# A change to a kernel

A Trainium2 kernel in Tile. Each change is traced through the code before it is run; then its result is given, and at the end why.

## The inputs

From the reference program:

~~~python
D_MODEL = 2048
BATCH = 1
SEQ = 256
DEPTH = 2
N_A_LAYERS = DEPTH // 2
N_B_LAYERS = DEPTH - N_A_LAYERS
CHUNK = 128
A_WIDTH = D_MODEL
A_GROUPS = 8
A_GROUP_DIM = A_WIDTH // A_GROUPS
HEAD_DIM = 64
N_Q_HEADS = D_MODEL // HEAD_DIM
N_KV_HEADS = 4
Q_PER_KV = N_Q_HEADS // N_KV_HEADS
WINDOW = 128
ROPE_THETA = 10000.0
D_FF = 4 * D_MODEL
LN_EPS = 1e-5
DEEPNORM_ALPHA = (2.0 * DEPTH) ** 0.25
DEEPNORM_BETA = (8.0 * DEPTH) ** -0.25
kernel_name = "yoco_sgu_swa_sink_deepnorm_trunk"
_drawn_inputs = setup_inputs
def setup_inputs(seed: int = 0) -> dict:
    key = jax.random.key(seed)
    ks = jax.random.split(key, 20)
    f32 = jnp.float32
    def nrm(k, shape, scale):
        return jax.random.normal(k, shape, f32) * scale
    x = jax.random.normal(ks[0], (BATCH, SEQ, D_MODEL), f32)
    a_w_in = nrm(ks[1], (N_A_LAYERS, D_MODEL, 2 * A_WIDTH), D_MODEL ** -0.5)
    a_b_in = nrm(ks[2], (N_A_LAYERS, 2 * A_WIDTH), 0.02)
    a_ln_v_g = 1.0 + nrm(ks[3], (N_A_LAYERS, A_WIDTH), 0.02)
    a_ln_v_b = nrm(ks[4], (N_A_LAYERS, A_WIDTH), 0.02)
    a_w_s = nrm(ks[5], (N_A_LAYERS, A_GROUPS, CHUNK, CHUNK), CHUNK ** -0.5)
    a_b_s = 1.0 + nrm(ks[6], (N_A_LAYERS, A_GROUPS, CHUNK), 0.1)
    a_w_out = nrm(ks[7], (N_A_LAYERS, A_WIDTH, D_MODEL), DEEPNORM_BETA * A_WIDTH ** -0.5)
    w_k = nrm(ks[8], (D_MODEL, N_KV_HEADS * HEAD_DIM), D_MODEL ** -0.5)
    w_v = nrm(ks[9], (D_MODEL, N_KV_HEADS * HEAD_DIM), DEEPNORM_BETA * D_MODEL ** -0.5)
    kv_w = jnp.concatenate([w_k, w_v], axis=-1)
    kv_b = nrm(ks[10], (2 * N_KV_HEADS * HEAD_DIM,), 0.02)
    b_w_q = nrm(ks[11], (N_B_LAYERS, D_MODEL, N_Q_HEADS * HEAD_DIM), D_MODEL ** -0.5)
    b_b_q = nrm(ks[12], (N_B_LAYERS, N_Q_HEADS * HEAD_DIM), 0.02)
    b_sinks = nrm(ks[13], (N_B_LAYERS, N_Q_HEADS), 1.0)
    b_w_o = nrm(ks[14], (N_B_LAYERS, N_Q_HEADS * HEAD_DIM, D_MODEL),
                DEEPNORM_BETA * (N_Q_HEADS * HEAD_DIM) ** -0.5)
    mlp_w_up = nrm(ks[15], (DEPTH, D_MODEL, D_FF), DEEPNORM_BETA * D_MODEL ** -0.5)
    mlp_w_down = nrm(ks[16], (DEPTH, D_FF, D_MODEL), DEEPNORM_BETA * D_FF ** -0.5)
    ln_g = 1.0 + nrm(ks[17], (DEPTH, 2, D_MODEL), 0.02)
    ln_b = nrm(ks[18], (DEPTH, 2, D_MODEL), 0.02)
    return {"x": x, "a_w_in": a_w_in, "a_b_in": a_b_in, "a_ln_v_g": a_ln_v_g,
            "a_ln_v_b": a_ln_v_b, "a_w_s": a_w_s, "a_b_s": a_b_s, "a_w_out": a_w_out,
            "kv_w": kv_w, "kv_b": kv_b, "b_w_q": b_w_q, "b_b_q": b_b_q,
            "b_sinks": b_sinks, "b_w_o": b_w_o, "mlp_w_up": mlp_w_up,
            "mlp_w_down": mlp_w_down, "ln_g": ln_g, "ln_b": ln_b}
def setup_inputs(seed=0):
    import zlib
    import numpy as np
    out = dict(_drawn_inputs(seed))
    spreads = {}
    factors = {'a_b_in': 8.0,
     'a_ln_v_g': 31.234,
     'a_ln_v_b': 31.882,
     'kv_b': 7.821,
     'b_b_q': 64.0,
     'b_sinks': 8.0,
     'a_b_s': 3.63,
     'b_w_q': 2.919}
    for name, (base, spread) in spreads.items():
        noise = np.random.default_rng([zlib.crc32(name.encode()), seed]).standard_normal(out[name].shape)
        drawn = base * np.exp(spread * noise) if base else spread * noise
        out[name] = __import__('jax').numpy.asarray(drawn.astype(out[name].dtype))
    for name, factor in factors.items():
        out[name] = (out[name] * factor).astype(out[name].dtype)
    return out
~~~

## The kernel

This version passes the check below. Parts that the changes do not touch are left out, as marked.

~~~python
from contextlib import ExitStack
from functools import partial
import numpy as np
import concourse.bass as bass
import concourse.tile as tile
from concourse import mybir
from concourse._compat import with_exitstack
from concourse.masks import make_identity
F32 = mybir.dt.float32
F32R = mybir.dt.float32r
AF = mybir.ActivationFunctionType
ALU = mybir.AluOpType
AX = mybir.AxisListType
P = 128
S = 256
NT = S // P
D = 2048
NK = D // P
DFF = 4 * D
CHUNKS = ((1024, 1),) * 6 + ((2048, 0),)
HD = 64
NQH = D // HD
NKV = 4
QPK = NQH // NKV
NG = 8
ALPHA = 4.0 ** 0.25
EPS = 1e-5
NEG = -3.0e38
TILE = 1024
RAW = 4
SLOTS = 5
EXTRA_SLOTS = 4
STATIONARY = (0, 5, 4, 7, 6, 2, 3)
HELD = (0, 1, 2, 4)
POOL_EVERY = 2
SCORES = (3, 5, 7)
FLIPS = (7, 9, 11)
VALUES = (9, 11, 13)
TAIL_LEAD = 6
TAIL_TURNS = (11, 12, 13, 13)
HEAD_LEAD = 8
HEAD_TURNS = (5, 7, 7, 8)
KV_TURNS = (4, 5, 6, 7)
class Weights:
    def __init__(self, tc, pool, wide, tiles, homes, operands):
        self.tc, self.nc, self.pool, self.wide = tc, tc.nc, pool, wide
        self.tiles, self.homes, self.operands = tiles, homes, operands
        self.others, self.by_pool = [], ()
        self.later = []
        self.borrowed, self.borrowed_from = [], 0
        self.raw, self.parts, self.held = {}, {}, []
        self.n_raw = self.n_split = self.n_used = 0
        self.free = {"w": SLOTS, "extra": 0}
        self.free_raw = {"w": RAW, "wide": 4}
        self.pair = None
        self.extra, self.extra_end = None, 0
        self.in_order = False
    def lend(self, pool, end):
        self.extra, self.extra_end = pool, end
        self.free["extra"] = EXTRA_SLOTS
    def borrow(self, tile, first):
        self.borrowed, self.borrowed_from = [(tile[:, i, 0], tile[:, i, 1]) for i in range(4)], first
    def _place(self, n):
        if n >= self.borrowed_from and self.borrowed:
            return "borrowed", *self.borrowed.pop(0)
        for kind, pool, bufs in (("extra", self.extra, EXTRA_SLOTS), ("w", self.pool, SLOTS)):
            left = self.extra_end - n
            if self.free[kind] and (0 < left <= EXTRA_SLOTS or left > 2 * EXTRA_SLOTS
                                    if kind == "extra" else not 0 < left <= EXTRA_SLOTS):
                self.free[kind] -= 1
                return kind, *(pool.tile([P, TILE], F32R, tag=f"w_{part}", bufs=bufs, name=f"w_{part}")
                               for part in ("hi", "lo"))
        return None
    def ahead(self, n_split=None):
        nc = self.nc
        n_split = len(self.operands) if n_split is None else n_split
        while self.n_split < min(n_split, len(self.operands)):
            place = self._place(self.n_split)
            if place is None:
                break
            kind, hi, lo = place
            at, plus, ended = self.operands[self.n_split]
            self.load(max(at, plus or 0) + 1)
            raw = self.raw[at]
            if plus is not None:
                nc.vector.tensor_tensor(out=raw, in0=raw, in1=self.raw[plus], op=ALU.add)
            for s in self.pieces(self.n_split):
                nc.scalar.copy(out=hi[:, s], in_=raw[:, s])
                engine = nc.gpsimd if self.n_split in self.by_pool else nc.vector
                sub = engine.tensor_tensor(out=lo[:, s], in0=raw[:, s], in1=hi[:, s].bitcast(F32),
                                           op=ALU.subtract)
                if self.in_order:
                    self.tc.keep_in_program_order(sub)
            for n in ended:
                self.raw.pop(n)
                self.free_raw[self.homes[n]] += 1
            self.parts[self.n_split] = (hi, lo, kind)
            self.n_split += 1
    def pieces(self, n):
        return [slice(0, TILE // 2), slice(TILE // 2, TILE)] if n == 0 else [slice(0, TILE)]
    def load(self, n):
        while self.n_raw < min(n, len(self.tiles)):
            home = self.homes[self.n_raw]
            if not self.free_raw[home]:
                break
            if home == "wide" and self.pair is None and self.free_raw[home] < 2:
                break
            self.free_raw[home] -= 1
            if home == "w":
                raw = self.pool.tile([P, TILE], F32, tag="w_raw", bufs=RAW, name="w_raw")
            elif self.pair is None:
                self.pair = self.wide.tile([P, 2, TILE], F32, tag="wide", name="w_wide")
                raw = self.pair[:, 0]
            else:
                raw, self.pair = self.pair[:, 1], None
            for s in self.pieces(self.n_raw):
                self.dma(raw[:, s], self.tiles[self.n_raw][:, s])
            self.raw[self.n_raw] = raw
            self.n_raw += 1
            if self.others:
                self.dma(*self.others.pop(0))
    def dma(self, out, in_):
        self.tc.keep_in_program_order(self.nc.sync.dma_start(out=out, in_=in_))
    def get(self, ahead=None):
        n = self.n_used
        self.n_used += 1
        self.ahead(None if ahead is None else n + 1 + ahead)
        self.load(len(self.tiles))
        for stages in self.later:
            stages.pop(0)()
        self.later[:] = [stages for stages in self.later if stages]
        hi, lo, kind = self.parts.pop(n)
        self.held.append(kind)
        return hi, lo
    def release(self):
        kind = self.held.pop(0)
        if kind != "borrowed":
            self.free[kind] += 1
@with_exitstack
def trunk(ctx: ExitStack, tc: tile.TileContext, t, out):
    nc = tc.nc
    const = ctx.enter_context(tc.tile_pool(name="const", bufs=1))
    wpool = ctx.enter_context(tc.tile_pool(name="wpool", bufs=1))
    big = ctx.enter_context(tc.tile_pool(name="big", bufs=1))
    bc = ctx.enter_context(tc.tile_pool(name="bc", bufs=2))
    work = ctx.enter_context(tc.tile_pool(name="work", bufs=2))
    small = ctx.enter_context(tc.tile_pool(name="small", bufs=2))
    psum = ctx.enter_context(tc.tile_pool(name="psum", bufs=2, space=bass.MemoryType.PSUM))
    tiles, homes, operands = [], [], []
    ends = {}
    def add_tiles(new):
        for w in new:
            tiles.append(w)
            homes.append("w")
            operands.append((len(tiles) - 1, None, (len(tiles) - 1,)))
    def add_strassen(new, home):
        r = len(tiles)
        tiles.extend(new)
        homes.extend([home] * 4)
        operands.extend([(r, None, ()), (r, r + 1, ()), (r + 1, r + 2, (r + 1,)), (r + 2, None, ()),
                         (r, r + 2, (r + 2,)), (r + 3, None, ()), (r, r + 3, (r, r + 3))])
    def tiles_of(name):
        w = t[name]
        return [w[i] for i in range(w.shape[0])]
    for name in ("win_v", "win_u", "wout", "mlp0", "kv", "wq", "wo", "mlp1"):
        if name.startswith("mlp"):
            up, down = tiles_of("up" + name[3:]), tiles_of("down" + name[3:])
            for width, rounds in CHUNKS:
                n_up, n_down = width * D // (P * TILE), width // 256
                add_tiles(up[:n_up])
                del up[:n_up]
                for n in range(rounds):
                    for g in range(width // 512):
                        add_strassen(down[:4], ("w", "wide")[g % 2])
                        del down[:4]
                for n in range(2 * rounds, 4):
                    add_tiles(down[:n_down])
                    del down[:n_down]
        else:
            some = tiles_of(name)
            if name == "wo":
                some = some[0:6] + some[8:14] + some[6:8] + some[14:]
            add_tiles(some)
        ends[name] = len(operands)
    weights = Weights(tc, wpool, bc, tiles, homes, operands)
    weights.by_pool = range(ends["kv"] + 4, ends["wq"], POOL_EVERY)
    ident = const.tile([P, P], F32, name="ident")
    make_identity(nc, ident)
    half = const.tile([P, 1], F32, name="half")
    nc.gpsimd.memset(half, -0.5)
    warm = const.tile([P, 1], F32, name="warm")
    nc.scalar.activation(out=warm, in_=half, func=AF.Gelu)
    zeros = work.tile([P, 512], F32, tag="part", name="zeros")
    nc.vector.memset(zeros, 0.0)
    for n in range(2):
        ps = psum.tile([P, 512], F32, tag="aux", name="ps_w")
        nc.tensor.matmul(out=ps, lhsT=zeros[:, 0:P], rhs=zeros, start=True, stop=True)
    def load_wide(name):
        c = bc.tile([P, D], F32, tag="wide", name=f"b_{name}")
        for s in (slice(0, D // 2), slice(D // 2, D)):
            weights.others.append((c[:, s], t[name][:, s].partition_broadcast(P)))
        return c
    def split(dst_hi, dst_lo, src):
        nc.scalar.copy(out=dst_hi, in_=src)
        nc.vector.tensor_tensor(out=dst_lo, in0=src, in1=dst_hi.bitcast(F32), op=ALU.subtract)
    def by_halves(x):
        return lambda k, part, tok: x[:, k, part * S + tok * P:part * S + (tok + 1) * P]
    def by_pairs(x):
        return lambda k, part, tok: x[:, k // 2, part, k % 2 * NT + tok, :]
    def row_steps(stat, apart=False, nk=NK):
        if apart:
            ps = [psum.tile([P, 512], F32, tag="mm", name="ps_r") for tok in range(NT)]
        else:
            both = psum.tile([P, NT, 512], F32, tag="mm", name="ps_r")
            ps = [both[:, tok, :] for tok in range(NT)]
        def step(i, tok, hi, lo):
            for j in range(2):
                k = 2 * i + j
                wh, wl = hi[:, j * 512:(j + 1) * 512], lo[:, j * 512:(j + 1) * 512]
                xh, xl = (stat(k, part, tok) for part in range(2))
                first, last = k == 0, k == nk - 1
                nc.tensor.matmul(out=ps[tok], lhsT=xh, rhs=wh, start=first, stop=False)
                nc.tensor.matmul(out=ps[tok], lhsT=xh, rhs=wl, start=False, stop=False)
                nc.tensor.matmul(out=ps[tok], lhsT=xl, rhs=wh, start=False, stop=last)
        return ps, [partial(step, i) for i in range(nk // 2)]
    def rows_product(stat, nk=NK):
        ps, steps = row_steps(stat, nk=nk)
        for i, step in enumerate(steps):
            hi, lo = weights.get()
            for tok in range(NT):
                step(tok, hi, lo)
            weights.release()
        return ps
    def col_steps(stat, merged=False):
        ps = psum.tile([P, 2, 2 * S], F32, tag="mm", name="ps_c")
        def step(i, tok, hi, lo):
            for j in range(4):
                k = 4 * i + j
                for b in range(2):
                    w = slice(j * 256 + b * P, j * 256 + (b + 1) * P)
                    first, last = k == 0, k == NK - 1
                    def high():
                        if tok is not None:
                            part, x = (a.rearrange("p (h t) -> p h t", h=2)[:, :, tok * P:(tok + 1) * P]
                                       for a in (ps[:, b, :], stat[:, k, :]))
                            nc.tensor.matmul(out=part, lhsT=hi[:, w], rhs=x,
                                             start=first and tok == 0, stop=last and tok == 1)
                        elif merged:
                            for h in range(2):
                                nc.tensor.matmul(out=ps[:, b, 0:S], lhsT=hi[:, w],
                                                 rhs=stat[:, k, h * S:(h + 1) * S],
                                                 start=first and h == 0, stop=last and h == 1)
                        else:
                            nc.tensor.matmul(out=ps[:, b, :], lhsT=hi[:, w], rhs=stat[:, k, :],
                                             start=first, stop=last)
                    def low():
                        if tok != 0:
                            nc.tensor.matmul(out=ps[:, b, 0:S], lhsT=lo[:, w], rhs=stat[:, k, 0:S],
                                             start=False, stop=False)
                    for half in ((low, high) if last else (high, low)):
                        half()
        return ps, [partial(step, i) for i in range(NK // 4)]
    def cols_product(stat, fillers=None, merged=False):
        ps, steps = col_steps(stat, merged)
        for i, step in enumerate(steps):
            hi, lo = weights.get()
            step(None, hi, lo)
            weights.release()
            if fillers is not None:
                fillers()
        return ps
    turns = []
    def skewed(steps, lead, done=None, turn_at=()):
        held = []
        for i in range(len(steps) + lead):
# ... lines 276 to 289 left out
    def gather_halves(ps, bias=None):
        part = work.tile([P, 2, S], F32, tag="part", name="part")
        if bias is None:
            nc.scalar.copy(out=part, in_=ps[:, :, S:])
        else:
            for b in range(2):
                nc.scalar.activation(out=part[:, b, :], in_=ps[:, b, S:], func=AF.Identity,
                                     bias=bias[:, b:b + 1])
        full = work.tile([P, 2, S], F32, tag="full", name="full")
        nc.vector.tensor_tensor(out=full, in0=ps[:, :, 0:S], in1=part, op=ALU.add)
        return full
    def stats_tile():
        return small.tile([P, NT, 4, 6], F32, tag="stats", name="stats")
    def moments(stats, tok):
        mv = small.tile([P, 2], F32, tag="mv", bufs=4, name="mv")
        nc.vector.bn_aggr(out=mv, in_=stats[:, tok])
        ve = small.tile([P, 1], F32, tag="ve", bufs=4, name="ve")
        nc.vector.tensor_scalar(out=ve, in0=mv[:, 1:2], scalar1=EPS, scalar2=None, op0=ALU.add)
        rstd = small.tile([P, 1], F32, tag="rstd", bufs=4, name="rstd")
        nc.gpsimd.tensor_tensor(out=rstd, in0=ve, in1=half, op=ALU.pow)
        return mv[:, 0:1], rstd
    def norm_rows(acc, stats, g, b, tok, done):
        mu, rstd = moments(stats, tok)
        shift = small.tile([P, 1], F32, tag="shift", bufs=4, name="shift")
# ... lines 314 to 329 left out
    def norm_transposed(acc, stats, g, b, xT, tok):
        def turn(q):
            pt = psum.tile([P, 4, P], F32, tag="aux", name="pt")
            for k in range(4):
                kk = slice((4 * q + k) * P, (4 * q + k + 1) * P)
                nc.tensor.transpose(out=pt[:, k, :], in_=acc[:, tok, kk], identity=ident)
            kk = slice(4 * q, 4 * q + 4)
            split(xT[:, kk, tok * P:(tok + 1) * P], xT[:, kk, S + tok * P:S + (tok + 1) * P], pt)
        norm_rows(acc, stats, g, b, tok, lambda q: turns.append(partial(turn, q)))
    def residual(acc, ps, n, stats, scale, toks=range(NT)):
        s = slice(n * 512, (n + 1) * 512)
        for tok in toks:
            nc.vector.scalar_tensor_tensor(out=acc[:, tok, s], in0=acc[:, tok, s], scalar=scale,
                                           in1=ps[tok], op0=ALU.mult, op1=ALU.add)
            if stats is not None:
                nc.vector.bn_stats(out=stats[:, tok, n, :], in_=acc[:, tok, s])
    def last_rows(x, stat, stats, scale, norm, norm_turns=True):
        ps, steps = row_steps(by_halves(stat), apart=True)
        def done(tok):
            weights.in_order = True
            residual(x, ps, 3, stats, scale, [tok])
            norm(tok)
        skewed(steps, TAIL_LEAD, done, TAIL_TURNS if norm_turns else ())
    def borrow(tag, first):
        if first < len(operands):
            weights.borrow(big.tile([P, 4, 2, TILE], F32R, tag=tag, name="lent"), first)
    def strassen_round(hT, groups, n, held, first, scale):
        own = {3: (0, 1, ALU.subtract), 5: (0, 0, ALU.add), 6: (1, 0, ALU.add)}
        def evict(o, bank):
            if o in own:
                tok, c, op = own[o]
                a = x[:, tok, (n + c) * 512:(n + c + 1) * 512]
                nc.vector.scalar_tensor_tensor(out=a, in0=a, scalar=scale, in1=bank,
                                               op0=ALU.mult, op1=op)
            elif first:
                nc.scalar.copy(out=held[:, HELD.index(o), :], in_=bank)
            else:
                a = held[:, HELD.index(o), :]
                nc.vector.tensor_tensor(out=a, in0=bank, in1=a, op=ALU.add)
        tiles = [psum.tile([P, 2, 512], F32, tag=tag, name="ps_s")
                 for tag in ("mm", "aux", "aux", "mm")]
        banks = [tiles[o // 2][:, o % 2, :] for o in range(7)]
        for g in range(groups):
            for o, a in enumerate(STATIONARY):
                hi, lo = weights.get()
                for j in range(2):
                    k = 2 * g + j
                    wh, wl = hi[:, j * 512:(j + 1) * 512], lo[:, j * 512:(j + 1) * 512]
                    xh, xl = hT[:, k, 0, a, :], hT[:, k, 1, a, :]
                    start, stop = k == 0, k == 2 * groups - 1
                    nc.tensor.matmul(out=banks[o], lhsT=xh, rhs=wh, start=start, stop=False)
                    nc.tensor.matmul(out=banks[o], lhsT=xh, rhs=wl, start=False, stop=False)
                    nc.tensor.matmul(out=banks[o], lhsT=xl, rhs=wh, start=False, stop=stop)
                weights.release()
                if g == groups - 1:
                    evict(o, banks[o])
        if scale != 1.0:
            a = x[:, 1, (n + 1) * 512:(n + 2) * 512]
            nc.scalar.mul(out=a, in_=a, mul=scale)
    def strassen_end(n, held):
        m1, m5, m7, m6 = (held[:, i, :] for i in range(4))
        (x11, x12), (x21, x22) = ([x[:, tok, (n + c) * 512:(n + c + 1) * 512] for c in range(2)]
                                  for tok in range(NT))
        for out, a, b, op in ((m6, m6, m1, ALU.subtract), (x11, x11, m1, ALU.add),
                              (x21, x21, m6, ALU.subtract), (x21, x21, m7, ALU.add),
                              (m5, m6, m5, ALU.subtract), (x12, x12, m5, ALU.add),
                              (x22, x22, m5, ALU.add), (x22, x22, m7, ALU.subtract)):
            yield partial(nc.vector.tensor_tensor, out=out, in0=a, in1=b, op=op)
    def mlp(x, xT, extra, norm, loads, tags, end):
        stats = stats_tile()
        x_tag, h_tag = tags
        helds, ends = {}, []
        for fc, (width, rounds) in enumerate(CHUNKS):
            last = fc == len(CHUNKS) - 1
            def act(c, ps):
                part = work.tile([P, 2, S], F32, tag="part", name="part")
                nc.scalar.copy(out=part, in_=ps[:, :, S:])
                full = work.tile([P, 2, S], F32, tag="full", name="full")
                def square():
                    nc.vector.tensor_tensor(out=full, in0=ps[:, :, 0:S], in1=part, op=ALU.add)
                    if rounds:
                        nc.scalar.activation(out=full, in_=full, func=AF.Relu)
                        nc.scalar.activation(out=full, in_=full, func=AF.Square)
                    else:
                        nc.vector.scalar_tensor_tensor(out=full, in0=full, scalar=0.0, in1=full,
                                                       op0=ALU.max, op1=ALU.mult)
                def keep():
                    if not rounds:
                        split(hT[:, 2 * c:2 * c + 2, 0:S], hT[:, 2 * c:2 * c + 2, S:], full)
                        return
                    a = full.rearrange("p b (t q) -> p (b t) q", t=NT)
                    b = work.tile([P, 4, P], F32, tag="part", name="sums")
                    nc.vector.tensor_tensor(out=b[:, 0:2], in0=a[:, 0:4:3],
                                            in1=a[:, 1:2].to_broadcast([P, 2, P]), op=ALU.subtract)
                    nc.vector.tensor_tensor(out=b[:, 2], in0=a[:, 0], in1=b[:, 1], op=ALU.add)
                    nc.vector.tensor_tensor(out=b[:, 3], in0=b[:, 2], in1=a[:, 2], op=ALU.subtract)
                    split(hT[:, c, 0, 0:4], hT[:, c, 1, 0:4], a)
                    split(hT[:, c, 0, 4:8], hT[:, c, 1, 4:8], b)
                weights.later.append([square, keep])
            c0 = 0
            if last:
                loads()
            if fc == 0:
                c0 = HEAD_LEAD // 4
                heads = [col_steps(xT) for _ in range(c0)]
                skewed([f for _, steps in heads for f in steps], HEAD_LEAD, turn_at=HEAD_TURNS)
            shape = [P, width // 256, 2, 8, P] if rounds else [P, NK, 2 * S]
            hT = big.tile(shape, F32R, tag=h_tag, name="hT")
            stat = by_pairs(hT) if rounds else by_halves(hT)
            scale = ALPHA if fc == 0 else 1.0
            with tc.manual_schedule(engines={mybir.EngineType.DVE, mybir.EngineType.Activation}):
                if fc == 0:
                    for c in range(c0):
                        act(c, heads[c][0])
                for c in range(c0, width // 256):
                    act(c, cols_product(xT))
                    if ends:
                        ends.pop(0)()
                    if c == 2:
                        weights.in_order = False
                if last:
                    borrow(x_tag, end)
                for n in range(0, 2 * rounds, 2):
                    first = n not in helds
                    if first:
                        helds[n] = extra.tile([P, 4, 512], F32, tag=f"held{n}", name="held")
                    strassen_round(hT, width // 512, n, helds[n], first, scale)
                for n in [n for n in helds if not any(n < 2 * r for _, r in CHUNKS[fc + 1:])]:
                    ends += strassen_end(n, helds.pop(n))
                for n in range(2 * rounds, 3 if last else 4):
                    residual(x, rows_product(stat, width // P), n, stats if last else None, scale)
            if last:
                last_rows(x, hT, stats, scale, partial(norm, stats, hT), end < len(operands))
    cos = const.tile([P, S], F32, name="cos")
    sin = const.tile([P, S], F32, name="sin")
    bk = const.tile([P, 2], F32, name="bk")
    bq = const.tile([P, NK], F32, name="bq")
    bvv = const.tile([P, NKV * HD], F32, name="bvv")
    sink = const.tile([P, NQH], F32, name="sink")
    mask = const.tile([P, 2 * P], F32, name="mask")
# ... lines 470 to 474 left out
    x = big.tile([P, NT, D], F32, tag="xa", name="x")
    xT = big.tile([P, NK, 2 * S], F32R, tag="A", name="xT")
    with tc.tile_pool(name="gating", bufs=1) as gp:
        raw = gp.tile([P, NK, S], F32, tag="uT", name="raw")
# ... lines 479 to 486 left out
        bv = gp.tile([P, NK, S], F32, tag="uT", name="bv").rearrange("p k s -> p (k s)")
# ... lines 488 to 490 left out
        bs = gp.tile([P, NG * P], F32, name="bs")
        wsT = gp.tile([P, NG, P], F32, name="wsT")
        lnv_g = bc.tile([P, D], F32, tag="wide", name="lnv_g")
        lnv_b = bc.tile([P, D], F32, tag="wide", name="lnv_b")
        bu = gp.tile([P, NK], F32, name="bu")
# ... lines 496 to 507 left out
        v = gp.tile([P, NT, D], F32, name="v")
        vstats = stats_tile()
        for n in range(4):
# ... lines 511 to 515 left out
            for tok in range(NT):
                tmp = work.tile([P, 512], F32, tag="part", name="tmp")
# ... lines 518 to 520 left out
        def norm_v():
            for tok in range(NT):
                mu, rstd = moments(vstats, tok)
                for q in range(4):
                    s = slice(q * 512, (q + 1) * 512)
                    nc.vector.scalar_tensor_tensor(out=v[:, tok, s], in0=v[:, tok, s], scalar=mu,
                                                   in1=lnv_g[:, s], op0=ALU.subtract, op1=ALU.mult)
                    nc.vector.scalar_tensor_tensor(out=v[:, tok, s], in0=v[:, tok, s], scalar=rstd,
                                                   in1=lnv_b[:, s], op0=ALU.mult, op1=ALU.add)
        uT = gp.tile([P, NK, S], F32, tag="uT", name="uT")
        yT = big.tile([P, NK, 2 * S], F32R, tag="B", name="yT")
        def gate(g):
            ps = psum.tile([P, 2, NT, P], F32, tag="aux", name="ps_g")
# ... lines 534 to 538 left out
            sg = work.tile([P, 2 * NT, P], F32, tag="part", name="sg")
# ... lines 540 to 542 left out
            y = work.tile([P, 2, S], F32, tag="full", name="y")
# ... lines 544 to 559 left out
    stats = stats_tile()
    g0, b0 = load_wide("ln_g00"), load_wide("ln_b00")
    with tc.tile_pool(name="extra0", bufs=1) as extra:
# ... lines 563 to 567 left out
        kept = []
        def norm(stats, hT, tok):
            kept[2:] = [hT]
            norm_transposed(x, stats, *kept, tok)
# ... lines 572 to 574 left out
    with tc.tile_pool(name="attn", bufs=2) as attn:
        def rope(full, scale):
            swap = attn.tile([P, 2, S], F32, tag="swap", name="swap")
# ... lines 578 to 592 left out
        psk, steps = col_steps(xT)
        psv = psum.tile([P, NT, 512], F32, tag="mm", name="ps_v")
        def v_step(i, tok, hi, lo):
            for j in range(4):
                k = 4 * i + j
                wh, wl = hi[:, j * 256:(j + 1) * 256], lo[:, j * 256:(j + 1) * 256]
                o = psv[:, tok, 0:256]
                xh = xT[:, k, tok * P:(tok + 1) * P]
                xl = xT[:, k, S + tok * P:S + (tok + 1) * P]
                first, last = k == 0, k == NK - 1
                nc.tensor.matmul(out=o, lhsT=xh, rhs=wh, start=first, stop=False)
                nc.tensor.matmul(out=o, lhsT=xh, rhs=wl, start=False, stop=False)
                nc.tensor.matmul(out=o, lhsT=xl, rhs=wh, start=False, stop=last)
        skewed(steps + [partial(v_step, i) for i in range(NK // 4)], HEAD_LEAD, turn_at=KV_TURNS)
        weights.in_order = False
        kr = rope(gather_halves(psk, bk), 1.0)
        kT = attn.tile([P, 2, NKV, S], F32R, bufs=1, name="kT")
# ... lines 610 to 617 left out
        vv = work.tile([P, NT, NKV, HD], F32, tag="full", name="vv")
        nc.vector.tensor_tensor(out=vv.rearrange("p n g d -> p n (g d)"), in0=psv[:, :, 0:256],
                                in1=bvv.unsqueeze(1).to_broadcast([P, NT, NKV * HD]), op=ALU.add)
        vp = attn.tile([P, NT, NKV, 2 * HD], F32R, bufs=1, name="vp")
        split(vp[:, :, :, 0:HD], vp[:, :, :, HD:], vv)
        oT = big.tile([P, NK, 2 * S], F32R, tag="B", name="oT")
        def attention(g, qT):
            units = [(0, 0, 8, 1), (1, 0, 4, 2), (1, 4, 4, 2)]
            st = {}
            def scores(u):
                n, h0, nh, nb = units[u]
                sc = psum.tile([P, 1024], F32, tag="aux", name="sc")
# ... lines 630 to 636 left out
                p = attn.tile([P, nh, w], F32, tag="p", bufs=3, name="p")
# ... lines 638 to 641 left out
                top = small.tile([P, nh], F32, tag="top", bufs=3, name="top")
# ... lines 643 to 645 left out
                es = small.tile([P, nh], F32, tag="es", bufs=3, name="es")
# ... lines 647 to 649 left out
                den = small.tile([P, nh], F32, tag="den", bufs=3, name="den")
# ... lines 651 to 654 left out
                rinv = small.tile([P, nh], F32, tag="rinv", bufs=3, name="rinv")
# ... lines 656 to 660 left out
            def flip(u):
                n, h0, nh, nb = units[u]
                p = st["p", u]
                ps = psum.tile([P, 8, P], F32, tag="aux", name="ps_p")
                for i in range(nh):
                    for b in range(nb):
                        nc.tensor.transpose(out=ps[:, i * nb + b, :], in_=p[:, i, b * P:(b + 1) * P],
                                            identity=ident)
                pT = bc.tile([P, 2, 8, P], F32R, tag="wide", name="pT")
                split(pT[:, 0], pT[:, 1], ps)
                st["pT", u] = pT
            def values(u):
# ... lines 673 to 675 left out
                ps = psum.tile([P, 2, 512], F32, tag="aux", name="ps_o")
# ... lines 677 to 682 left out
                part = work.tile([P, 512], F32, tag="part", name="part_o")
                o = work.tile([P, 512], F32, tag="full", name="o")
# ... lines 685 to 695 left out
        steps = []
        slot = 0
        def do_steps():
            nonlocal slot
            slot += 1
            for at, step in sorted((s for s in steps if s[0] <= slot), key=lambda s: s[0]):
                step()
            steps[:] = [s for s in steps if s[0] > slot]
        for g in range(NKV):
            qT = attn.tile([P, QPK, S], F32R, tag="qT", bufs=1, name="qT")
            for c in range(2):
                ps = cols_product(xT, do_steps, merged=True)
                q = work.tile([P, 2, S], F32, tag="full", name="q")
# ... lines 709 to 721 left out
        stats = stats_tile()
        both = [row_steps(by_halves(oT)) for _ in range(2)]
        for n, tiles in ((0, range(6)), (1, range(6)), (0, range(6, 8)), (1, range(6, 8))):
# ... lines 725 to 733 left out
    extra = ctx.enter_context(tc.tile_pool(name="extra1", bufs=1))
# ... lines 735 to 738 left out
    wide = []
    def norm_out(stats, hT, tok):
        def store(q):
            s = slice(q * 512, (q + 1) * 512)
            nc.sync.dma_start(out=out[tok * P:(tok + 1) * P, s], in_=x[:, tok, s])
        norm_rows(x, stats, *wide, tok, store)
    mlp(x, oT, extra, norm_out, lambda: wide.extend((load_wide("ln_g11"), load_wide("ln_b11"))),
        ("B", "A"), ends["mlp1"])
def row_tiles(w):
    k, n = w.shape
    return w.reshape(k // 256, 2, P, n // 512, 512).transpose(3, 0, 2, 1, 4).reshape(-1, P, TILE)
def col_tiles(w):
    k, n = w.shape
    return w.reshape(k // 512, 4, P, n // 256, 256).transpose(3, 0, 2, 1, 4).reshape(-1, P, TILE)
def strassen_tiles(w):
    b = w.reshape(-1, 2, 2, P, 2, 512).transpose(0, 2, 4, 3, 1, 5).reshape(-1, 4, P, TILE)
    return b[:, [0, 1, 3, 2]].reshape(-1, P, TILE)
def down_tiles(w):
    parts, at = [], 0
    for width, rounds in CHUNKS:
        rows = w[at:at + width]
        at += width
        parts += [strassen_tiles(rows[:, n * 1024:(n + 1) * 1024]) for n in range(rounds)]
        if rounds < 2:
            parts.append(row_tiles(rows[:, rounds * 1024:]))
    return np.concatenate(parts)
def by_partition(v):
    return v.reshape(-1, P).T
def tables():
    f32 = np.float32
    freq = f32(10000.0) ** (-np.arange(0, HD, 2, dtype=f32) / f32(HD))
    ang = np.arange(S, dtype=f32)[:, None] * freq[None, :]
    cos, sin = np.cos(ang).T, np.sin(ang).T
    return np.concatenate([cos] * 4).astype(f32), np.concatenate([-sin, sin] * 2).astype(f32)
def layout(i):
    a = {k: np.asarray(v) for k, v in i.items()}
# ... lines 775 to 797 left out
def kernel(**inputs):
    import concourse.bacc as bacc
    from concourse.bass_utils import run_bass_kernel_spmd
    arrays = layout(inputs)
    nc = bacc.Bacc("TRN2", target_bir_lowering=False, num_devices=1)
    t = {k: nc.dram_tensor(f"in_{k}", v.shape, mybir.dt.from_np(v.dtype), kind="ExternalInput").ap()
         for k, v in arrays.items()}
    out = nc.dram_tensor("out", (S, D), F32, kind="ExternalOutput").ap()
    with tile.TileContext(nc) as tc:
        trunk(tc, t, out)
    r = run_bass_kernel_spmd(nc, [{f"in_{k}": v for k, v in arrays.items()}], core_ids=[0])
    return r.results[0]["out"].reshape(1, S, D)
~~~

## The check

Each version is built for the chip and then run in the instruction-level simulator with its race detector on. The run must end, and the outputs must be finite and agree with the reference within bounds. A version can fail by a data race, a semaphore race, a deadlock, NaN or inf, wrong values, a read of memory that it has not written, or a refusal by the build. The simulator fills memory that was never written with NaN and refuses most reads of bytes that still belong to an earlier tile. Tile gives a tile its slot at its first write; tiles of one tag take their slots in the order in which the code first writes them, while other ready work may be reordered; a deadlock over slots is found when the kernel is built.

## Change 1, to the kernel above

~~~diff
--- before.py
+++ after.py
@@ -30,8 +30,8 @@
 RAW = 4
 SLOTS = 5
 EXTRA_SLOTS = 4
-STATIONARY = (0, 5, 4, 7, 6, 2, 3)
-HELD = (0, 1, 2, 4)
+STATIONARY = (0, 7, 5, 4, 6, 2, 3)
+HELD = (0, 2, 3, 4)
 POOL_EVERY = 2
 SCORES = (3, 5, 7)
 FLIPS = (7, 9, 11)
@@ -41,6 +41,20 @@
 HEAD_LEAD = 8
 HEAD_TURNS = (5, 7, 7, 8)
 KV_TURNS = (4, 5, 6, 7)
+def down_steps(groups, rounds):
+    plain = [("plain", (n, i)) for n in range(2 * rounds, 4) for i in range(2 * groups)]
+    if not rounds:
+        return plain
+    steps = []
+    for part in (range(4), range(4, 7)):
+        steps += [("strassen", (g, o)) for g in range(groups) for o in part]
+    every = -(-len(steps) // len(plain))
+    out = []
+    for i, step in enumerate(steps):
+        out.append(step)
+        if (i + 1) % every == 0 and plain:
+            out.append(plain.pop(0))
+    return out + plain
 class Weights:
     def __init__(self, tc, pool, wide, tiles, homes, operands):
         self.tc, self.nc, self.pool, self.wide = tc, tc.nc, pool, wide
@@ -79,13 +93,14 @@
             if place is None:
                 break
             kind, hi, lo = place
-            at, plus, ended = self.operands[self.n_split]
-            self.load(max(at, plus or 0) + 1)
+            at, add, ended = self.operands[self.n_split]
+            self.load(max((at,) + (add or ())) + 1)
             raw = self.raw[at]
-            if plus is not None:
-                nc.vector.tensor_tensor(out=raw, in0=raw, in1=self.raw[plus], op=ALU.add)
             for s in self.pieces(self.n_split):
                 nc.scalar.copy(out=hi[:, s], in_=raw[:, s])
+                if add is not None:
+                    into, plus = (self.raw[n] for n in add)
+                    nc.vector.tensor_tensor(out=into, in0=into, in1=plus, op=ALU.add)
                 engine = nc.gpsimd if self.n_split in self.by_pool else nc.vector
                 sub = engine.tensor_tensor(out=lo[:, s], in0=raw[:, s], in1=hi[:, s].bitcast(F32),
                                            op=ALU.subtract)
@@ -153,12 +168,26 @@
             tiles.append(w)
             homes.append("w")
             operands.append((len(tiles) - 1, None, (len(tiles) - 1,)))
-    def add_strassen(new, home):
-        r = len(tiles)
-        tiles.extend(new)
-        homes.extend([home] * 4)
-        operands.extend([(r, None, ()), (r, r + 1, ()), (r + 1, r + 2, (r + 1,)), (r + 2, None, ()),
-                         (r, r + 2, (r + 2,)), (r + 3, None, ()), (r, r + 3, (r, r + 3))])
+    def add_down(width, rounds, down):
+        groups = width // 512
+        at = {}
+        for kind, i in down_steps(groups, rounds):
+            if kind == "plain":
+                add_tiles([down.pop(0)])
+                continue
+            g, o = i
+            for name in {0: ("B11",), 1: ("B22", "B12"), 5: ("B21",)}.get(o, ()):
+                at[g, name] = len(tiles)
+                tiles.append(down.pop(0))
+                homes.append("wide" if name in ("B11", "B12") else "w")
+            b11, b12, b22, b21 = (at.get((g, name)) for name in ("B11", "B12", "B22", "B21"))
+            operands.append([(b11, None, ()),
+                             (b22, (b11, b12), ()),
+                             (b11, (b12, b22), ()),
+                             (b12, (b11, b22), (b12, b22)),
+                             (b11, None, ()),
+                             (b21, (b11, b21), (b21,)),
+                             (b11, None, (b11,))][o])
     def tiles_of(name):
         w = t[name]
         return [w[i] for i in range(w.shape[0])]
@@ -166,16 +195,10 @@
         if name.startswith("mlp"):
             up, down = tiles_of("up" + name[3:]), tiles_of("down" + name[3:])
             for width, rounds in CHUNKS:
-                n_up, n_down = width * D // (P * TILE), width // 256
+                n_up = width * D // (P * TILE)
                 add_tiles(up[:n_up])
                 del up[:n_up]
-                for n in range(rounds):
-                    for g in range(width // 512):
-                        add_strassen(down[:4], ("w", "wide")[g % 2])
-                        del down[:4]
-                for n in range(2 * rounds, 4):
-                    add_tiles(down[:n_down])
-                    del down[:n_down]
+                add_down(width, rounds, down)
         else:
             some = tiles_of(name)
             if name == "wo":
@@ -200,9 +223,13 @@
         for s in (slice(0, D // 2), slice(D // 2, D)):
             weights.others.append((c[:, s], t[name][:, s].partition_broadcast(P)))
         return c
+    def high(dst_hi, src):
+        nc.scalar.copy(out=dst_hi, in_=src)
+    def low(dst_lo, src, dst_hi):
+        nc.vector.tensor_tensor(out=dst_lo, in0=src, in1=dst_hi.bitcast(F32), op=ALU.subtract)
     def split(dst_hi, dst_lo, src):
-        nc.scalar.copy(out=dst_hi, in_=src)
-        nc.vector.tensor_tensor(out=dst_lo, in0=src, in1=dst_hi.bitcast(F32), op=ALU.subtract)
+        high(dst_hi, src)
+        low(dst_lo, src, dst_hi)
     def by_halves(x):
         return lambda k, part, tok: x[:, k, part * S + tok * P:part * S + (tok + 1) * P]
     def by_pairs(x):
@@ -353,8 +380,9 @@
     def borrow(tag, first):
         if first < len(operands):
             weights.borrow(big.tile([P, 4, 2, TILE], F32R, tag=tag, name="lent"), first)
-    def strassen_round(hT, groups, n, held, first, scale):
-        own = {3: (0, 1, ALU.subtract), 5: (0, 0, ALU.add), 6: (1, 0, ALU.add)}
+    def strassen_steps(hT, groups, n, held, first, scale):
+        own = {1: (0, 1, ALU.subtract), 5: (0, 0, ALU.add), 6: (1, 0, ALU.add)}
+        banks = {}
         def evict(o, bank):
             if o in own:
                 tok, c, op = own[o]
@@ -366,26 +394,26 @@
             else:
                 a = held[:, HELD.index(o), :]
                 nc.vector.tensor_tensor(out=a, in0=bank, in1=a, op=ALU.add)
-        tiles = [psum.tile([P, 2, 512], F32, tag=tag, name="ps_s")
-                 for tag in ("mm", "aux", "aux", "mm")]
-        banks = [tiles[o // 2][:, o % 2, :] for o in range(7)]
-        for g in range(groups):
-            for o, a in enumerate(STATIONARY):
-                hi, lo = weights.get()
-                for j in range(2):
-                    k = 2 * g + j
-                    wh, wl = hi[:, j * 512:(j + 1) * 512], lo[:, j * 512:(j + 1) * 512]
-                    xh, xl = hT[:, k, 0, a, :], hT[:, k, 1, a, :]
-                    start, stop = k == 0, k == 2 * groups - 1
-                    nc.tensor.matmul(out=banks[o], lhsT=xh, rhs=wh, start=start, stop=False)
-                    nc.tensor.matmul(out=banks[o], lhsT=xh, rhs=wl, start=False, stop=False)
-                    nc.tensor.matmul(out=banks[o], lhsT=xl, rhs=wh, start=False, stop=stop)
-                weights.release()
-                if g == groups - 1:
-                    evict(o, banks[o])
-        if scale != 1.0:
-            a = x[:, 1, (n + 1) * 512:(n + 2) * 512]
-            nc.scalar.mul(out=a, in_=a, mul=scale)
+            if o == 6 and scale != 1.0:
+                a = x[:, 1, (n + 1) * 512:(n + 2) * 512]
+                nc.scalar.mul(out=a, in_=a, mul=scale)
+        def step(g, o):
+            if o not in banks:
+                two = psum.tile([P, 2, 512], F32, tag="aux", name="ps_s")
+                banks[o], banks[o + 1] = two[:, 0, :], two[:, 1, :]
+            hi, lo = weights.get()
+            for j in range(2):
+                k = 2 * g + j
+                wh, wl = hi[:, j * 512:(j + 1) * 512], lo[:, j * 512:(j + 1) * 512]
+                xh, xl = (hT[:, k, part, STATIONARY[o], :] for part in range(2))
+                start, stop = k == 0, k == 2 * groups - 1
+                nc.tensor.matmul(out=banks[o], lhsT=xh, rhs=wh, start=start, stop=False)
+                nc.tensor.matmul(out=banks[o], lhsT=xh, rhs=wl, start=False, stop=False)
+                nc.tensor.matmul(out=banks[o], lhsT=xl, rhs=wh, start=False, stop=stop)
+            weights.release()
+            if g == groups - 1:
+                evict(o, banks[o])
+        return step
     def strassen_end(n, held):
         m1, m5, m7, m6 = (held[:, i, :] for i in range(4))
         (x11, x12), (x21, x22) = ([x[:, tok, (n + c) * 512:(n + c + 1) * 512] for c in range(2)]
@@ -398,34 +426,41 @@
     def mlp(x, xT, extra, norm, loads, tags, end):
         stats = stats_tile()
         x_tag, h_tag = tags
-        helds, ends = {}, []
+        held, ends = None, []
         for fc, (width, rounds) in enumerate(CHUNKS):
             last = fc == len(CHUNKS) - 1
             def act(c, ps):
                 part = work.tile([P, 2, S], F32, tag="part", name="part")
                 nc.scalar.copy(out=part, in_=ps[:, :, S:])
                 full = work.tile([P, 2, S], F32, tag="full", name="full")
-                def square():
+                def gather():
                     nc.vector.tensor_tensor(out=full, in0=ps[:, :, 0:S], in1=part, op=ALU.add)
-                    if rounds:
-                        nc.scalar.activation(out=full, in_=full, func=AF.Relu)
-                        nc.scalar.activation(out=full, in_=full, func=AF.Square)
-                    else:
+                    if not rounds:
                         nc.vector.scalar_tensor_tensor(out=full, in0=full, scalar=0.0, in1=full,
                                                        op0=ALU.max, op1=ALU.mult)
-                def keep():
-                    if not rounds:
-                        split(hT[:, 2 * c:2 * c + 2, 0:S], hT[:, 2 * c:2 * c + 2, S:], full)
-                        return
-                    a = full.rearrange("p b (t q) -> p (b t) q", t=NT)
+                if not rounds:
+                    hi, lo = (hT[:, 2 * c:2 * c + 2, i * S:(i + 1) * S] for i in range(2))
+                    weights.later.append([gather, partial(high, hi, full), partial(low, lo, full, hi)])
+                    return
+                a = full.rearrange("p b (t q) -> p (b t) q", t=NT)
+                his, los = ([hT[:, c, i, h:h + 4] for h in (0, 4)] for i in range(2))
+                sums = []
+                def square():
+                    nc.scalar.activation(out=full, in_=full, func=AF.Relu)
+                    nc.scalar.activation(out=full, in_=full, func=AF.Square)
+                def add():
                     b = work.tile([P, 4, P], F32, tag="part", name="sums")
                     nc.vector.tensor_tensor(out=b[:, 0:2], in0=a[:, 0:4:3],
                                             in1=a[:, 1:2].to_broadcast([P, 2, P]), op=ALU.subtract)
                     nc.vector.tensor_tensor(out=b[:, 2], in0=a[:, 0], in1=b[:, 1], op=ALU.add)
                     nc.vector.tensor_tensor(out=b[:, 3], in0=b[:, 2], in1=a[:, 2], op=ALU.subtract)
-                    split(hT[:, c, 0, 0:4], hT[:, c, 1, 0:4], a)
-                    split(hT[:, c, 0, 4:8], hT[:, c, 1, 4:8], b)
-                weights.later.append([square, keep])
+                    high(his[0], a)
+                    sums.append(b)
+                def both():
+                    high(his[1], sums[0])
+                    low(los[0], a, his[0])
+                weights.later.append([gather, square, add, both,
+                                      lambda: low(los[1], sums[0], his[1])])
             c0 = 0
             if last:
                 loads()
@@ -449,15 +484,29 @@
                         weights.in_order = False
                 if last:
                     borrow(x_tag, end)
-                for n in range(0, 2 * rounds, 2):
-                    first = n not in helds
+                strassen, rows = None, {}
+                if rounds:
+                    first = held is None
                     if first:
-                        helds[n] = extra.tile([P, 4, 512], F32, tag=f"held{n}", name="held")
-                    strassen_round(hT, width // 512, n, helds[n], first, scale)
-                for n in [n for n in helds if not any(n < 2 * r for _, r in CHUNKS[fc + 1:])]:
-                    ends += strassen_end(n, helds.pop(n))
-                for n in range(2 * rounds, 3 if last else 4):
-                    residual(x, rows_product(stat, width // P), n, stats if last else None, scale)
+                        held = extra.tile([P, 4, 512], F32, name="held")
+                    strassen = strassen_steps(hT, width // 512, 0, held, first, scale)
+                for kind, i in down_steps(width // 512, rounds):
+                    if kind == "strassen":
+                        strassen(*i)
+                        continue
+                    n, i = i
+                    if n == 3 and last:
+                        break
+                    if n not in rows:
+                        rows[n] = row_steps(stat, nk=width // P)
+                    hi, lo = weights.get()
+                    for tok in range(NT):
+                        rows[n][1][i](tok, hi, lo)
+                    weights.release()
+                    if i == width // 256 - 1:
+                        residual(x, rows[n][0], n, stats if last else None, scale)
+                if rounds and not any(r for _, r in CHUNKS[fc + 1:]):
+                    ends += strassen_end(0, held)
             if last:
                 last_rows(x, hT, stats, scale, partial(norm, stats, hT), end < len(operands))
     cos = const.tile([P, S], F32, name="cos")
@@ -750,18 +799,20 @@
 def col_tiles(w):
     k, n = w.shape
     return w.reshape(k // 512, 4, P, n // 256, 256).transpose(3, 0, 2, 1, 4).reshape(-1, P, TILE)
-def strassen_tiles(w):
-    b = w.reshape(-1, 2, 2, P, 2, 512).transpose(0, 2, 4, 3, 1, 5).reshape(-1, 4, P, TILE)
-    return b[:, [0, 1, 3, 2]].reshape(-1, P, TILE)
 def down_tiles(w):
-    parts, at = [], 0
+    out, at = [], 0
     for width, rounds in CHUNKS:
-        rows = w[at:at + width]
+        c = w[at:at + width].reshape(-1, P, 4, 512)
         at += width
-        parts += [strassen_tiles(rows[:, n * 1024:(n + 1) * 1024]) for n in range(rounds)]
-        if rounds < 2:
-            parts.append(row_tiles(rows[:, rounds * 1024:]))
-    return np.concatenate(parts)
+        for kind, i in down_steps(width // 512, rounds):
+            if kind == "plain":
+                n, k = i
+                out.append(c[2 * k:2 * k + 2, :, n])
+                continue
+            g, o = i
+            for r, n in {0: ((0, 0),), 1: ((1, 1), (0, 1)), 5: ((1, 0),)}.get(o, ()):
+                out.append(c[4 * g + r:4 * g + 4:2, :, n])
+    return np.stack(out).transpose(0, 2, 1, 3).reshape(-1, P, TILE)
 def by_partition(v):
     return v.reshape(-1, P).T
 def tables():
~~~

### Trace

1. The diff, hunk by hunk.
   - `STATIONARY` is reordered and `HELD` is renumbered to match.
   - `down_steps` is new: one order for operands, host tiles and matmuls.
   - `Weights.ahead`: `add` is now a pair of raw indices, applied between the `hi` copy and the `lo` subtract.
   - `add_down` replaces `add_strassen`: B11 and B12 live in "wide", B22 and B21 in "w".
   - `high` and `low` are split out of `split`.
   - `strassen_steps`: seven banks come from tag "aux", two per tile, and `own` moves 3 to 1.
   - `act`: the deferred work becomes five stages (three in the plain chunk) instead of two; the "sums" tile of tag "part" is first written in stage three.
   - `mlp`: one loop interleaves Strassen steps and plain row steps, the latter in tag "mm".
   - `down_tiles` follows the same order on the host.

2. Is the algebra still right? The adds run as follows. At o=1 raw is B22 and B11 becomes B11+B12. At o=2 raw is that sum and B12 becomes B12+B22. At o=3 raw is B12+B22 and B11 becomes B11+B12+B22. Step o=4 uses that sum; at o=5 raw is B21 and B11 gains B21; o=6 uses the total. Before, the order was B11, B11+B12, B12+B22, B22, triple, B21, total with `(0, 5, 4, 7, 6, 2, 3)`. Now B22 moves to second place and `(0, 7, 5, 4, 6, 2, 3)` moves 7 with it. `HELD = (0, 2, 3, 4)` still names m1, m5, m7, m6, and `own[1]` is still B22's product. The `into` tile is never the `raw` that the `lo` subtract reads. The algebra holds.

3. Do host tiles match? Width 1024 has `groups` 2, so 14 Strassen steps and 8 plain ones, `every = 2`. Both sides walk the same list. `c[4 * g + r:4 * g + 4:2, :, n]` takes blocks 4g+r and 4g+r+2, which is the old (g, j, r) reshape; for o=1 the names (B22, B12) match ((1,1),(0,1)). The last chunk has 32 plain tiles in n-major order, and `break` at n == 3 leaves 8 operands to `last_rows`. It matches.

4. Can `self.raw[at]` be missing? Per chunk the wide tiles are B11 and B12 of g=0, then of g=1: two pairs in two slots. At (1,0) two of four are free, enough for `self.free_raw[home] < 2` not to break. The next chunk's B11 stands behind 16 "w" tiles, of which four at most are loaded and not ended, so every earlier wide tile has been counted back. "w" holds at most one B22 across a plain tile. No required tile is blocked.

5. PSUM. "aux" holds tiles for o=0,1 and o=2,3 through both groups; o=4 takes a third tile after (1,1) has evicted the first, and o=6 a fourth after (1,3). The two tags remain four banks each. Plain rows for n=2 use one "mm" tile, evicted at the fourth plain step, then n=3 takes another. Each accumulation group owns its bank, which agrees with the Trainium skill's PSUM page on one open group per bank and quadrant. This closes.

6. Is hT written before it is read? After the last `act(3)`, five gets complete it: (0,0), (0,1), plain 0, (0,2), (0,3). Column pair 3 is first read at (1,0), after plain 1, by which time `low(los[1], ...)` has been emitted. Column pair 2 ends in the first get, and (0,0) reads pairs 0 and 1. The order closes.

7. Tag "part" in the steady state. `work` has `bufs=2`. `act(c)` writes part_c; get 1 reads it (`gather`); get 3 writes sums_c; get 4 runs `both`; get 5 runs the last `low`, which reads sums_c. `act(c+1)` falls after get 4 and writes part_{c+1}: slot one holds sums_c, slot two is free since part_c ended. The pair fits when one act is in flight.

8. The first chunk has two acts in flight. `c0 = HEAD_LEAD // 4` is 2, and inside the manual schedule `act(0)` and `act(1)` run back to back: part_0 and part_1 take both slots. Then `cols_product(xT)` for c=2 makes four gets, and each pops one stage of both lists:
   - get 1: gather, gather; part_0 and part_1 end.
   - get 2: square, square.
   - get 3: add, add; sums_0 and sums_1 take both slots.
   - get 4: both, both, reading the sums on Activation.

   The fifth stage of each list, `lambda: low(los[1], sums[0], his[1])`, is left. Now `act(2, ...)` is called, and it emits at once `nc.scalar.copy(out=part, in_=ps[:, :, S:])`, a third "part" tile. Both slots belong to sums whose last readers have not yet been emitted.

9. Can those readers get ahead of the copy? They are vector instructions, emitted in get 5, the first get of c=3. The block is under `tc.manual_schedule(engines={mybir.EngineType.DVE, mybir.EngineType.Activation})`, read here as keeping both engines in program order. In `get`, `self.ahead(...)` comes before the `later` loop. The preceding step released one weight slot, so `ahead` splits an operand: `nc.scalar.copy(out=hi...)`, then a vector subtract that reads `hi`. The orders are then:
   - Activation: part_2 copy, then hi copy.
   - Vector: lo subtract, then low(sums_0), low(sums_1).

   The part_2 copy needs a slot, hence low(sums_0) or low(sums_1). Both stand behind the lo subtract, which needs the hi copy, which stands behind the part_2 copy. The ring is closed.

10. Could something break the ring? No split in get 5 would break it, but a slot freed by `weights.release()` in the preceding step is taken again by `_place`, and operands remain for the whole kernel. `by_pool` covers only part of wq, so the subtract is on the vector engine. "full" offers no way out, being another tag. The old code had two stages, `square` and `keep`, both done by get 2, so both sums were finished before `act(2)`; the five stages remove that. `skewed` is partly left out, but it runs before `act(0)` and cannot retire sums that do not yet exist.

11. Remaining places, briefly. `held` is one tile in `extra` for all six chunks, and `strassen_end(0, held)` feeds `ends` for the last chunk. The plain chunk's `act` uses no sums tile. The `scale` multiply moves to o == 6 of the last group, once per chunk, before `strassen_end` touches that quarter. Nothing here comes before step 9.

12. Weighing. Values, tile order, PSUM banks and raw counts close. The slot ring in the first chunk of the first mlp does not: it depends on no timing, only on program order on two engines and two "part" slots. The forecast is a deadlock over slots, most likely reported while the kernel is built. The remaining doubt is how strictly the manual schedule orders the two engines.

Verdict before the run: it deadlocks (chance of passing: 8 in 100).

### Result

The version deadlocked.

~~~text
DeadlockException: Deadlock detected!
Tile part_2771 (needed by I-2772, InstTensorCopy from kernel.py::434) is waiting for a slot of tag 'part' (without tag= or offset=, a tile's tag is its name) of pool 'work' (bufs=2); all of that tag's slots are held by sums_2720, sums_2725.
Tile w_raw_2805 (needed by I-2806, InstDMACopy from kernel.py::138) is waiting for a slot of tag 'w_raw' (without tag= or offset=, a tile's tag is its name) of pool 'wpool' (bufs=4); all of that tag's slots are held by w_raw_2664, w_raw_2668, w_raw_2718, w_raw_2780.
Tile ps_r_2905 (needed by I-2918, InstMatmult from kernel.py::249) is waiting for a slot of tag 'mm' of pool 'psum' (bufs=2); all of that tag's slots are held by ps_c_2658, ps_c_2774.
If the tiles on a line above must be live at the same time, raise bufs= for their tag or give some of them another tag.
  line 857, in kernel: with tile.TileContext(nc) as tc:
~~~

## Trying a fix

Steps 8 and 9 found it: part_2771 is the copy in `act(2, ...)`, and sums_2720 and sums_2725 hold both slots (bufs=2) until their fifth stages. Those readers must be emitted before that copy; a separate "sums" tag would cost space whose total is not printed.

~~~diff
--- before.py
+++ after.py
@@ -478,5 +478,11 @@
                         act(c, heads[c][0])
                 for c in range(c0, width // 256):
-                    act(c, cols_product(xT))
+                    ps = cols_product(xT)
+                    if c == c0:
+                        for stages in weights.later:
+                            while stages:
+                                stages.pop(0)()
+                        weights.later.clear()
+                    act(c, ps)
                     if ends:
                         ends.pop(0)()
~~~

At c=2 of the first chunk both remaining `low` stages now precede the third "part" copy on the vector engine, and need only copies already emitted on Activation. The ring opens without another tile. In later chunks the list is empty there, and a single act needs two slots. The w_raw and ps_r waits look like consequences. The remaining risk is a value or race fault in the new interleaving, which the early deadlock would have hidden. Chance of passing: 85 in 100.

The patched version passed the check.

The pass confirms that emitting the two remaining `low` stages before the third `part` copy opens the ring and that no second fault was hidden; the patched version was not run on a chip. The patch cures the fault and keeps all five stages. It gives up a little spreading: at c=2 of each mlp's first chunk the last stage no longer waits for the next `get`. The same loop serves both mlps, so no other printed place needs mending.

## Why change 1 failed

The deciding rule, from the message and the code, is that when all of its tag's slots are held a tile waits until the last readers of one holder have run, so the holders may not all have a last reader that waits, through engines kept in program order, on work that stands behind the new tile's first write. Here the first write is a `nc.scalar.copy` on Activation and the last readers are the two `low` stages on the vector engine, emitted after it. Before the change the two stages were both popped well inside the four `get` calls that precede the next `act`. The build stops while the instructions are being ordered, so no program exists and nothing reaches a chip.

The trace in hindsight. The forecast was right, by the right cause. Step 8 decided it. Step 9's ring beyond the two sums fits the message but is not named in it. It rests on how `manual_schedule` orders two engines, which step 12 left as its doubt; the deadlock settles that no order was found, not which links closed. The patched version's pass bears out that the place of the last readers mattered, and is likewise silent on the other links.

One false step, 11: "once per chunk". `scale = ALPHA if fc == 0 else 1.0` with `scale != 1.0` makes the multiply run in the first chunk only, once per mlp. The verdict does not depend on it. Step 10's "operands remain for the whole kernel" is too wide, since none are left to split near the end; many are left at the first chunk, where it is used. Step 4's 16 "w" tiles between chunks recount correctly, and the message names no `wide` slot. The trace named no second fault, and the run of the patched version showed none.

To carry over. When deferred work popped one stage per call is cut into more stages, count the stages against the calls before the next first write of the same tag, at the point where most items are in flight, and find where the last reader of each tile is emitted. If it comes after that write, look on each engine kept in program order for work between them that ties the reader to the write.
